# A change to a kernel

A Trainium2 kernel in raw Bass. Each change is traced through the code before it is run; then its result is given, and at the end why.

## The inputs

From the reference program:

~~~python
D_MODEL = 1024
BATCH = 1
SEQ = 1024
DEPTH = 1
DEC_BATCH = 8
DEC_SEQ = 4
PAST_LEN = 1024
PAGE_SIZE = 128
HEAD_DIM = 64
N_HEADS_A = D_MODEL // HEAD_DIM
D_ATTN = N_HEADS_A * HEAD_DIM
DILATED_BRANCHES = ((128, 1), (512, 4), (2048, 16))
MAX_WINDOW = max(w for w, _ in DILATED_BRANCHES)
BLK = 128
ATTN_SCALE = HEAD_DIM ** -0.5
N_BUCKETS = 32
MAX_EXACT = N_BUCKETS // 2
MAX_DISTANCE = MAX_WINDOW
SSM_HEAD_DIM = 64
N_HEADS_S = D_MODEL // SSM_HEAD_DIM
D_SSM = N_HEADS_S * SSM_HEAD_DIM
SSM_GROUPS = 2
D_STATE = 128
CONV_WIDTH = 4
CONV_DIM = D_SSM + 2 * SSM_GROUPS * D_STATE
SSD_CHUNK = 128
D_MIX = D_ATTN + D_SSM
D_IN_PROJ = 3 * D_ATTN + D_SSM + CONV_DIM + N_HEADS_S
D_FF = 4 * D_MODEL
EPS = 1e-6
kernel_name = 'hymba_dilated_ssd_decoder_step'
_drawn_inputs = setup_inputs
def setup_inputs(seed: int = 0) -> dict:
    key = jax.random.key(seed)
    ks = jax.random.split(key, 24)
    nrm = jax.random.normal
    win_buf = min(MAX_WINDOW, PAST_LEN)
    def gain(k, n):
        return 1.0 + 0.05 * nrm(k, (DEPTH, n), jnp.float32)
    dt0 = jnp.exp(jax.random.uniform(ks[12], (DEPTH, N_HEADS_S), jnp.float32, math.log(1e-3), math.log(1e-1)))
    return {
        'x_prompt': nrm(ks[0], (BATCH, SEQ, D_MODEL), jnp.float32),
        'x_sample': nrm(ks[1], (DEC_BATCH, DEC_SEQ, D_MODEL), jnp.float32),
        'cache_attn_k': nrm(ks[2], (DEPTH, DEC_BATCH, win_buf, N_HEADS_A, HEAD_DIM), jnp.float32),
        'cache_attn_v': nrm(ks[3], (DEPTH, DEC_BATCH, win_buf, N_HEADS_A, HEAD_DIM), jnp.float32),
        'state_conv': nrm(ks[4], (DEPTH, DEC_BATCH, CONV_WIDTH - 1, CONV_DIM), jnp.float32),
        'state_ssm': 0.1 * nrm(ks[5], (DEPTH, DEC_BATCH, N_HEADS_S, SSM_HEAD_DIM, D_STATE), jnp.float32),
        'norm_mix': gain(ks[6], D_MODEL),
        'w_in': nrm(ks[7], (DEPTH, D_MODEL, D_IN_PROJ), jnp.float32) * D_MODEL ** -0.5,
        'q_norm': gain(ks[8], HEAD_DIM),
        'k_norm': gain(ks[9], HEAD_DIM),
        'rel_bias': 0.5 * nrm(ks[10], (N_BUCKETS, N_HEADS_A), jnp.float32),
        'conv_w': nrm(ks[11], (DEPTH, CONV_WIDTH, CONV_DIM), jnp.float32) * CONV_WIDTH ** -0.5,
        'conv_b': 0.01 * nrm(ks[13], (DEPTH, CONV_DIM), jnp.float32),
        'dt_bias': dt0 + jnp.log(-jnp.expm1(-dt0)),
        'a_log': jnp.log(jax.random.uniform(ks[14], (DEPTH, N_HEADS_S), jnp.float32, 1.0, 16.0)),
        'd_skip': 1.0 + 0.1 * nrm(ks[15], (DEPTH, N_HEADS_S), jnp.float32),
        'ssm_norm': gain(ks[16], D_SSM),
        'w_out': nrm(ks[17], (DEPTH, D_MIX, D_MODEL), jnp.float32) * D_MIX ** -0.5,
        'norm_ffn': gain(ks[18], D_MODEL),
        'w_up': nrm(ks[19], (DEPTH, D_MODEL, D_FF), jnp.float32) * D_MODEL ** -0.5,
        'w_down': nrm(ks[20], (DEPTH, D_FF, D_MODEL), jnp.float32) * D_FF ** -0.5,
    }
def setup_inputs(seed=0):
    import zlib
    import numpy as np
    out = dict(_drawn_inputs(seed))
    spreads = {}
    factors = {'q_norm': 8.0, 'conv_b': 2.808}
    for name, (base, spread) in spreads.items():
        noise = np.random.default_rng([zlib.crc32(name.encode()), seed]).standard_normal(out[name].shape)
        drawn = base * np.exp(spread * noise) if base else spread * noise
        out[name] = jnp.asarray(drawn.astype(out[name].dtype))
    for name, factor in factors.items():
        out[name] = (out[name] * factor).astype(out[name].dtype)
    return out
~~~

## The kernel

This version passes the check below. Parts that the changes do not touch are left out, as marked.

~~~python
import math
from contextlib import ExitStack
from dataclasses import dataclass
import numpy as np
import concourse.bass as bass
from concourse import mybir
from concourse.alu_op_type import AluOpType as ALU
ACT = mybir.ActivationFunctionType
F32 = mybir.dt.float32
F32R = mybir.dt.float32r
AX = mybir.AxisListType.X
P = 128
D = 1024
KD = D // P
SEQ = 1024
NT = SEQ // P
NB_DEC, T_DEC = 8, 4
NS = NB_DEC * T_DEC
NTOK = SEQ + NS
NPAD = SEQ + P
PAST = 1024
HD = 64
NH = D // HD
NPAIR = NH // 2
XBC = 1536
NSTATE = 128
WIDTH = 4
DFF = 4 * D
EPS = 1e-6
QK_TILES, XBC_TILES, Z_TILES = 2 * KD, XBC // P, KD
# ... lines 31 to 34 left out
LMAX = PAST + T_DEC - 1
# ... lines 36 to 38 left out
NKEY = FAR + DENSE + T_DEC
VT = (FAR + DENSE) // P
NG = 3
TG = NTOK // NG
# ... lines 43 to 46 left out
C_IDENT, C_UPPER, C_LOWER, C_ONES, C_HEADONE = 0, P, 2 * P, 3 * P, 4 * P
C_UPPER_S, C_LOWER_S = 5 * P, 5 * P + NS
C_BMASK = C_LOWER_S + NS
C_BROW = C_BMASK + NB_DEC * NS
C_DIAG = C_BROW + NB_DEC
C_SEL = C_DIAG + D
C_END = C_SEL + T_DEC
def shape_constants():
    c = np.zeros((P, C_END), np.float32)
    r = np.arange(P)
    c[:, C_IDENT:C_IDENT + P] = np.eye(P)
    c[:, C_UPPER:C_UPPER + P] = r[:, None] <= r[None, :]
# ... lines 59 to 71 stand in the diff
    return c
def distance_constants():
    dist = LMAX - np.arange(LLEN)
    exact = NBUCKET // 2
    df = np.maximum(dist, 1).astype(np.float32)
    top = max(w for w, _ in BRANCHES)
    large = exact + (np.log(df / np.float32(exact)) / np.float32(math.log(top / exact))
                     * np.float32(NBUCKET - exact)).astype(np.int32)
    bucket = np.where(dist < exact, np.maximum(dist, 0), np.minimum(large, NBUCKET - 1))
    out = np.zeros((NBUCKET + 1, LLEN), np.float32)
    out[bucket, np.arange(LLEN)] = 1.0
    count = sum(((dist >= 0) & (dist <= w) & (dist % d == 0)).astype(np.int32) for w, d in BRANCHES)
    out[NBUCKET] = np.where(count > 0, np.log(np.maximum(count, 1)), NEG)
# ... lines 85 to 91 left out
        self.dram = dram
# ... lines 93 to 123 left out
    def c(self, start, width, rows=P):
        return self.const[0:rows, start:start + width]
# ... lines 126 to 131 left out
def skew_sample(kit, eng):
    dram = kit.dram
    table_of, rows = dram["table"].tensor, dram["bias_sample"].rearrange("(h t) c -> h t c", h=NH)
# ... lines 135 to 141 left out
class Ring:
    def __init__(self, kit, mem):
        def sb(n, d=F32):
            return mem.enter_context(kit.nc.sbuf_tensor(n, [P, 2, D], d))
        self.raw = sb("w_raw")
        self.hi, self.lo = (sb(n, F32R)[:].rearrange("p j (k m) -> p j k m", k=KD) for n in ("w_hi", "w_lo"))
        self.loaded = kit.sems("w_loaded", 2)
# ... lines 149 to 178 left out
V_ORDER = (0, 1, 3, 2)
DT_GROUP, V_PARTS = 2, 4
V_WIDTH = (VW, VW, VW + NH, VW)
NTT = NT + 1
def project(kit, small, ring, x_hi, x_lo, x_rinv, neg_a):
    nc, dram = kit.nc, kit.dram
# ... lines 185 to 188 left out
    with ExitStack() as mem:
        def sb(n, s, d=F32):
            return mem.enter_context(nc.sbuf_tensor(n, s, d))
# ... lines 192 to 211 left out
        acc = [mem.enter_context(nc.psum_tensor(f"proj_ps{j}", [P, 3 * 512], F32)) for j in range(2)]
# ... lines 213 to 220 left out
        dist_made, dist_copied, zeroed, q_scaled = (kit.sems(n) for n in ("dist_made", "dist_copied", "proj_zeroed",
# ... lines 222 to 233 left out
        with nc.Block() as block:
            @block.sync
            def _(sp):
# ... lines 237 to 271 left out
                for n, (o, t) in enumerate(items):
                    s, rows, g = n % 3, rows_of(t), V_ORDER[o]
# ... lines 274 to 345 left out
            def _(pe):
# ... lines 347 to 392 left out
                for g, (c, w) in enumerate(GROUPS):
# ... lines 394 to 396 left out
                    if g == 1:
                        for t in range(NTT):
                            rows = rows_of(t)
# ... lines 400 to 405 left out
                for n, (o, t) in enumerate(items):
                    rows, w = rows_of(t), V_WIDTH[o]
# ... lines 408 to 428 left out
            def _(act):
# ... lines 430 to 490 left out
                def keep_v(n):
                    o, t = items[n]
                    s, rows = n % 3, rows_of(t)
# ... lines 494 to 520 left out
            def _(dve):
# ... lines 522 to 569 left out
                def keep_dt(n):
                    t = items[n][1]
                    rows = rows_of(t)
# ... lines 573 to 608 left out
def weave(kit, block, opening, ring, x_hi, x_lo, x_rinv, neg_a):
    nc, dram = kit.nc, kit.dram
    score, piece = tick_table()
    FIRST, LAST = min(score), max(piece) + 2
    NX, NZ, BASE = XBC_TILES, Z_TILES, QK_TILES
    ND = NX + NZ
    UNITS = 3 * KD
# ... lines 616 to 629 left out
    total = sum(pe_cost(n) for n in range(FIRST, LAST + 1)) + 0.48 * UNITS * ND
# ... lines 631 to 677 left out
    with ExitStack() as mem:
        def sb(n, s, d=F32):
            return mem.enter_context(nc.sbuf_tensor(n, s, d))
# ... lines 681 to 692 left out
        half, th = sb("silu_half", [P, PRE]), sb("silu_tanh", [P, CONV])
        dta, cum_t = sb("ssd_dta", [P, NT, NH]), oT[:, 0:P]
        acc = mem.enter_context(nc.psum_tensor("dense_ps", [P, 3 * 512], F32))
        s_ps = mem.enter_context(nc.psum_tensor("att_s_ps", [P, 1024], F32))
        t_ps = [mem.enter_context(nc.psum_tensor(f"att_t_ps{j}", [P, 512], F32)) for j in range(2)]
# ... lines 698 to 760 left out
        def _(pool):
# ... lines 762 to 772 left out
            def keep_tail(d):
                pool.wait_ge(evicted, 3 * (d + 1))
                rows = pre[:, SEQ:PRE + T_DEC].rearrange("p (b t) -> p b t", b=NB_DEC + 1)
# ... lines 776 to 800 left out
        def _(pe):
# ... lines 802 to 861 left out
            steps = dta[:].rearrange("p n h -> p (n h)")
# ... lines 863 to 879 left out
        def _(dve):
# ... lines 881 to 911 left out
            def evict(d):
                dve.wait_ge(ring.made, BASE + d + 1)
                if d < NX:
# ... lines 915 to 918 left out
                    for g, (c, w) in enumerate(GROUPS):
                        wp = min(w, SEQ - c)
                        mv = dve.tensor_tensor(pre[:, WIDTH - 1 + c:WIDTH - 1 + c + wp], bank(acc, c, wp),
                                               x_rinv[:, c:c + wp], ALU.mult)
                        if wp < w:
                            mv = dve.tensor_tensor(sample(pre)[:, :, WIDTH - 1:],
# ... lines 925 to 985 left out
        def _(act):
# ... lines 987 to 1035 left out
            def store_feat(d):
                if d < NX:
                    rows = dram["xbc"][d * P:(d + 1) * P, :]
# ... lines 1039 to 1042 left out
                else:
                    rows = dram["z"][(d - NX) * P:(d - NX + 1) * P, :]
                    for g, (c, w) in enumerate(GROUPS if d == ND - 1 else ((0, NTOK),)):
                        act.wait_ge(activated, d + g + 1)
                        act.dma_start(rows[:, c:c + w], half[:, c:c + w]).then_inc(feat_stored, 16)
# ... lines 1048 to 1052 left out
            act.activation(cum_t, pv_ps[:, 3 * P:4 * P], ACT.Copy).then_inc(opening.sums_kept, 1)
            act.wait_ge(opening.sums_kept, 1)
            act.dma_start(dram["cum_rows"], cum_t).then_inc(opening.rows_stored, 16)
            act.activation(opening.cum[:].rearrange("p n h -> p (n h)"), pv_ps[:, 0:P], ACT.Copy).then_inc(opening.sums_kept, 1)
            act.activation(opening.decays[:].rearrange("p s n h -> p (s n h)"), pv_ps[:, 0:3 * P],
                           ACT.Exp).then_inc(opening.sums_kept, 1)
            for n in range(FIRST - 1, END + 1):
# ... lines 1060 to 1068 left out
                if n >= 0 and h < NH:
                    if n % TICKS == 1:
                        cast_k(h)
                        cast_q(h, slice(0, HD))
                    if n % TICKS == 2:
                        cast_q(h, slice(HD, P))
# ... lines 1075 to 1106 left out
class Opening:
    def __init__(self, kit, mem):
        def sb(n, s):
            return mem.enter_context(kit.nc.sbuf_tensor(n, s, F32))
# ... lines 1111 to 1116 stand in the diff
            return mem.enter_context(kit.nc.sbuf_tensor(n, s, F32))
# ... lines 1118 to 1123 stand in the diff
        sp.dma_start(self.w_raw[:, u % 2, :], dram["w_out"][o, :, s * D:(s + 1) * D]).then_inc(self.w_loaded[u % 2], 16)
    def load_a(self, sp, dram, k):
        sp.dma_start(self.stage[:, k % 3, 0:SEQ], dram["mix"][k * P:(k + 1) * P, :]).then_inc(self.a_loaded[k % 3], 16)
    def load(self, sp, dram):
# ... lines 1128 to 1133 stand in the diff
            self.load_a(sp, dram, k)
KP = 2
# ... lines 1136 to 1139 left out
def mixers(kit, block, opening, woven, ahead, skip, y_all, y_sums):
    nc, dram = kit.nc, kit.dram
    R = NH * T_DEC
# ... lines 1143 to 1145 left out
    with ExitStack() as mem:
        def sb(n, s, d=F32):
            return mem.enter_context(nc.sbuf_tensor(n, s, d))
        def ps(n, w):
            return mem.enter_context(nc.psum_tensor(n, [P, w], F32))
        dt, cum, decays = opening.dt, opening.cum, opening.decays
        zT, b_tok = sb("ssd_z", [P, KD, P]), sb("ssd_btok", [P, 2 * P])
        q_all, bias, bias_new = sb("sa_q", [P, NPAIR, NS]), sb("sa_bias", [R, NKEYS]), sb("sa_biasnew", [R, T_DEC])
        low, den, rden = sb("sa_min", [R, 1]), sb("sa_den", [R, 1]), sb("sa_rden", [P, 1])
        xdt, xw, xbc_odd = sb("ssd_xdt", [P, D]), sb("ssd_xw", [P, D]), sb("ssd_xbc1", [P, XBC_TILES, P])
# ... lines 1156 to 1159 left out
        y_even, cb, y_odd, mixm_odd = sb("ssd_y0", [P, D]), sb("ssd_cb", [P, 2, P]), sb("ssd_y1", [P, D]), sb("ssd_m1", [P, NH, P])
        mixm, xbc, y = (mixm_even, mixm_odd), (xbc_even, xbc_odd), (y_even, y_odd)
# ... lines 1162 to 1164 left out
        new_stack, state = sb("sa_vnew", [P, D], F32R), sb("ssd_state", [P, D])
        skipped, own = sb("ssd_skip", [P, KD, P]), sb("sa_own", [P, D])
        sq = skipped
        oT = ahead.oT
        x_ps, in_ps, off_ps = (ps(f"ssd_{n}", 512) for n in ("xturn", "in", "off"))
        s_ps = ps("sa_s", 1024)
        misc_ps, y_ps, t_ps = ps("ssd_misc", 512), ps("ssd_yturn", 512), ps("sa_t", 512)
        OUT = 448
        mixed = Mixed()
        loaded, rows_loaded = kit.sems("ssd_loaded", 2), kit.sems("ssd_rows", 2)
        z_loaded = kit.sems("ssd_zloaded")
        (zeroed, x_turned, bcb_made, x_kept, xdt_made, xw_made, btok_kept, cb_masked,
         seg_low, seg_exp, mix_made, in_made, off_made, y_scaled, y_summed, y_turned, skip_made, y_skipped,
# ... lines 1178 to 1191 left out
        mixed.k_used, mixed.in_made, mixed.y_turned, mixed.mix_made = k_used, in_made, y_turned, mix_made
# ... lines 1193 to 1196 left out
        def heads(ap):
            return ap.rearrange("p (h c) -> p h c", c=HD)
        def per_head(ap, w=HD):
            return ap.unsqueeze(2).broadcast_to([P, ap.shape[1], w])
        def half(g):
# ... lines 1202 to 1277 left out
        def _(pe):
# ... lines 1279 to 1301 left out
            def sample_values(b, t):
# ... lines 1303 to 1314 left out
                first, second = (high_by_low, stacked) if t == VT - 1 else (stacked, high_by_low)
# ... lines 1316 to 1441 left out
        def _(pool):
            def place(b):
                if b:
                    pool.wait_ge(k_used, KB * b)
                for h in range(2):
                    if b or h:
                        pool.wait_ge(placed, 2 * b + h)
                    rows = q_diag[h * HD:(h + 1) * HD]
# ... lines 1450 to 1473 left out
            def sum_squares(n):
                by_group = sq[:].rearrange("p (g f) t -> p g f t", g=2)
# ... lines 1476 to 1602 left out
        def _(dve):
# ... lines 1604 to 1682 left out
            def keep_out(b):
                dve.wait_ge(gathered, b + 1)
                dve.tensor_copy(oT[:, :, b * T_DEC:(b + 1) * T_DEC],
                                t_ps[:, OUT:OUT + KD * T_DEC].rearrange("p (f t) -> p f t", f=KD)).then_inc(o_kept, 1)
# ... lines 1687 to 1733 left out
def outward(kit, block, mixed, ahead, spent, neg_a, skip, gain, gain_ffn, h, y_sums):
    nc, dram = kit.nc, kit.dram
    sums, sq = y_sums[:, 0, :], y_sums[:, 1, :]
    QS = KD * KD
    PIECES = [7 + KD * (i // 3) + (0, 3, 6)[i % 3] for i in range(2 * NB_DEC)]
    OFF_AT = {q: i // 2 for i, q in enumerate(PIECES) if i % 2 == 0}
    STATE_AT = {q: i // 2 for i, q in enumerate(PIECES) if i % 2 == 1}
# ... lines 1741 to 1743 left out
    with ExitStack() as mem:
        def sb(n, s, d=F32):
            return mem.enter_context(nc.sbuf_tensor(n, s, d))
        w_raw, stage, oT, xbc, zT, dt = ahead.w_raw, ahead.stage, ahead.oT, ahead.xbc, ahead.zT, ahead.dt
        with ExitStack() as early:
# ... lines 1749 to 1761 stand in the diff
        yT = h[:, :, SEQ:NTOK]
# ... lines 1763 to 1772 stand in the diff
        with ExitStack() as early:
            in_ps, off_ps = (early.enter_context(nc.psum_tensor(f"ss_{n}", [P, D], F32)) for n in ("in", "off"))
# ... lines 1775 to 1781 stand in the diff
        x_loaded, part_stored = kit.sems("wo_x", 3), kit.sems("part_stored", 3)
        a_hi_made, a_lo_made, as_made, a_used, b_used = (kit.sems(f"mix_{n}") for n in ("hi", "lo", "sample", "used", "bused"))
# ... lines 1784 to 1786 left out
        ys_squared, ys_summed, ys_floored, ys_rooted, ys_scaled, ys_hi, ys_lo = (kit.sems(f"ys_{n}") for n in (
# ... lines 1788 to 1790 left out
        (dta_made, x_turned, bc_made, sums_made, kept, cb_masked, steps_made, seg_made, seg_exp, mix_made, xdt_made,
         xw_made, in_made, in_kept, zeroed, owned, off_made, off_summed, state_made, total_made, total_exp, decayed,
         updated, y_turned, finish) = (kit.sems(f"ss_{n}") for n in (
             "dta_done", "xturned", "bc", "sums", "kept", "cbm", "stepsd", "segd", "sege", "mixd", "xdtd", "xwd",
             "ind", "ink", "zero", "owned", "offd", "offs", "std", "totm", "tote", "dec", "upd", "yturned", "finish"))
        x_hi_made, x_lo_made = kit.sems("ffn_xhi"), kit.sems("ffn_xlo")
        ffn_summed, ffn_rooted, ffn_inverted, eps_set = (kit.sems(f"ffn_{n}") for n in ("summed", "rooted", "inverted", "eps"))
        retired = kit.retired
        spent.close()
        kit.open_part(primed=True)
        f_loaded, f_hi_made, f_split, f_used = (kit.sems(f"wf_{n}", 2) for n in ("loaded", "hi", "split", "used"))
        up_made, relued, r_squared, r_hi_made, r_split = (kit.sems(f"ff_{n}", 2) for n in ("up", "relu", "sq", "hi", "split"))
        down_made, f_added, y_stored = kit.sems("ff_down", 2), kit.sems("ff_added", 2), kit.sems("ff_stored")
        acc = [acc_b, acc_a]
# ... lines 1805 to 1812 stand in the diff
                    body(i, n)
                for n in range(2):
# ... lines 1815 to 1818 left out
        def _(pool):
            skip_x, sum_squares = mixed.pool_tail
            pool.wait_ge(mixed.k_used, mixed.scores)
            for u in range(2 * KD):
# ... lines 1823 to 1828 left out
                elif u >= 2:
# ... lines 1830 to 1854 left out
        def _(sp):
# ... lines 1856 to 1867 left out
            def load_state(b):
                if b >= 3:
                    sp.wait_ge(state_stored[b % 3], 16 * (b // 3))
                sp.dma_start(state[:, b % 3, :], dram["state_in"][b]).then_inc(state_loaded[b % 3], 16)
            for k in range(3, KD):
                sp.wait_ge(a_lo_made, k - 2)
                ahead.load_a(sp, dram, k)
                if k == 4:
                    sp.wait_ge(mixed.gated, mixed.chunks)
                    sp.wait_ge(mixed.in_made, 2 * mixed.chunks)
# ... lines 1878 to 1881 left out
            for q in range(QS):
# ... lines 1883 to 1888 left out
                if q - 5 in STATE_AT and STATE_AT[q - 5] + 3 < NB_DEC:
                    load_state(STATE_AT[q - 5] + 3)
# ... lines 1891 to 1917 left out
        def _(pe):
# ... lines 1919 to 1931 left out
                if k == KD - 1 and o < KD - 1 and NG - 1 in groups:
                    mm.then_inc(w_used, 1)
# ... lines 1934 to 1957 stand in the diff
            pe.wait_ge(mixed.y_summed, 2 * mixed.chunks)
            pe.wait_ge(mixed.state_summed, 2 * mixed.chunks)
# ... lines 1960 to 1967 left out
                if k == 5:
                    norm_sums(last)
# ... lines 1970 to 1992 stand in the diff
                else:
                    if q == 0:
                        pe.wait_ge(as_made, 2)
                    step(q, (2,))
                if q == KD:
# ... lines 1998 to 2016 stand in the diff
                pe.wait_ge(w_split, u + 1)
                for k in range(KD):
# ... lines 2019 to 2027 left out
                                           stop=(k == KD - 1 and wt is w_lo))
                return mm
# ... lines 2030 to 2040 stand in the diff
            pe.wait_ge(ys_lo, 1)
# ... lines 2042 to 2047 left out
            def chunk(i, first):
                for f in range(FT):
# ... lines 2050 to 2059 left out
                    for k in range(KD):
                        if first and f == 0:
                            pe.wait_ge(x_lo_made, k + 1)
                            if k == KD - 3:
                                pe.wait_ge(summed, KD - 1)
                                for c, w in GROUPS:
                                    mm = pe.matmul(bank(acc[1], c, w), kit.c(C_ONES, P), sums[:, c:c + w],
# ... lines 2067 to 2096 left out
        def _(act):
            def cast_a(k):
                act.wait_ge(a_loaded[k % 3], 16 * (k // 3 + 1))
                act.activation(m_hi[:, k, 0:SEQ], stage[:, k % 3, 0:SEQ], ACT.Copy).then_inc(a_hi_made, 1)
            square = mixed.act_tail
            act.wait_ge(mixed.k_used, mixed.scores)
            act.wait_ge(mixed.in_made, 2 * mixed.chunks - 2)
            act.wait_ge(mixed.mix_made, 4 * mixed.chunks)
# ... lines 2105 to 2114 left out
            act.wait_ge(mixed.o_kept, NB_DEC)
            act.activation(m_hi[:, :, SEQ:NTOK], oT[:], ACT.Copy).then_inc(as_made, 1)
# ... lines 2117 to 2138 stand in the diff
                act.wait_ge(a_used, k + 1)
                act.wait_ge(y_scaled, k + 1)
                act.activation(m_hi[:, k, 0:SEQ], h[:, k, 0:SEQ], ACT.Copy).then_inc(b_hi_made, 1)
            for k in range(KD):
                cast_b(k)
                if k == 3:
                    act.wait_ge(finish, 5)
                    act.activation(sq_s[:], yT, ACT.Square).then_inc(ys_squared, 1)
            act.wait_ge(ys_floored, 2)
            act.activation(root_s[:], root_s[:], ACT.Sqrt).then_inc(ys_rooted, 1)
            act.wait_ge(ys_scaled, 1)
            act.activation(m_hi[:, :, SEQ:NTOK], yT, ACT.Copy).then_inc(ys_hi, 1)
            for j in range(3):
                act.wait_ge(state_stored[j], 16 * len(range(j, NB_DEC, 3)))
# ... lines 2153 to 2157 left out
            def cast_x(k):
                act.wait_ge(b_used, k + 1)
                act.activation(m_hi[:, k, :], h[:, k, :], ACT.Copy, scale=gain_ffn[:, k:k + 1]).then_inc(x_hi_made, 1)
# ... lines 2161 to 2169 left out
            act.activation(grouped(rinv), in_banks(acc[1]), ACT.Sqrt, bias=eps[:], scale=1.0 / D).then_inc(ffn_rooted, 1)
            act.wait_ge(kit.primed, kit.primes)
            with act.Fori(0, NFC) as i:
                for f in range(FT):
# ... lines 2174 to 2181 left out
                    act.activation(r_hi[:, f, :], r_sq[:, j, :], ACT.Copy).then_inc(r_hi_made[j], 1)
# ... lines 2183 to 2189 left out
        def _(dve):
# ... lines 2191 to 2198 left out
            def evict(o):
# ... lines 2200 to 2204 left out
                for c, w in GROUPS:
                    dve.tensor_tensor(stage[:, o % 3, c:c + w], stage[:, o % 3, c:c + w], bank(acc_a, c, w),
# ... lines 2207 to 2234 stand in the diff
                dve.wait_ge(y_rooted, k // (KD // 2) + 1)
                dve.scalar_tensor_tensor(out=h[:, k, 0:SEQ], in0=h[:, k, 0:SEQ], scalar=gain[:, k:k + 1],
# ... lines 2237 to 2252 left out
            split_a(6)
            split_a(7)
# ... lines 2255 to 2315 stand in the diff
                              ALU.add).then_inc(ys_floored, 1)
            dve.wait_ge(ys_floored, 1)
            dve.reciprocal(root_s[:], root_s[:]).then_inc(ys_floored, 1)
            dve.wait_ge(ys_rooted, 1)
            for k in range(KD):
                mv = dve.scalar_tensor_tensor(out=h[:, k, SEQ:NTOK], in0=h[:, k, SEQ:NTOK], scalar=gain[:, k:k + 1],
                                              in1=root_s[:, k // (KD // 2), :], op0=ALU.mult, op1=ALU.mult)
            mv.then_inc(ys_scaled, 1)
            dve.wait_ge(ys_hi, 1)
            dve.tensor_tensor(m_lo[:, :, SEQ:NTOK], yT, m_hi[:, :, SEQ:NTOK].bitcast(F32),
                              ALU.subtract).then_inc(ys_lo, 1)
            def add_square(o):
# ... lines 2328 to 2330 left out
                dve.tensor_tensor(sums, sums, sq, ALU.add).then_inc(summed, 1)
            def add_part(o):
# ... lines 2333 to 2337 left out
                dve.tensor_tensor(grouped(h[:, o, :]), grouped(h[:, o, :]), in_banks(acc_of(o)),
                                  ALU.add).then_inc(added, 1)
# ... lines 2340 to 2358 left out
            with dve.Fori(0, NFC) as i:
# ... lines 2360 to 2369 left out
                for o in range(KD):
# ... lines 2371 to 2374 left out
                    dve.tensor_tensor(grouped(h[:, o, :]), grouped(h[:, o, :]), in_banks(acc[j]), ALU.add).then_inc(f_added[j], 1)
# ... lines 2376 to 2379 left out
def build(nc, dram):
    with ExitStack() as stack:
        kit = Kit(nc, stack, dram)
# ... lines 2383 to 2401 left out
        ahead = Ahead(kit, stack, ahead_sems)
        second = kit.open_part()
# ... lines 2404 to 2414 left out
def lay_out(a):
    f = {k: np.asarray(v) for k, v in a.items()}
    w_in = f["w_in"][0]
    q, k, v, z, xbc, dt = np.split(w_in, [D, 2 * D, 3 * D, 4 * D, 4 * D + XBC], axis=1)
# ... lines 2419 to 2457 left out
    arrays, dram = {}, {}
    for name, a in lay_out(inputs).items():
        arrays[f"in_{name}"] = a
        dram[name] = nc.dram_tensor(f"in_{name}", a.shape, F32, kind="ExternalInput").ap()
    for name, shape in _OUTS.items():
        dram[name] = nc.dram_tensor(f"out_{name}", shape, F32, kind="ExternalOutput").ap()
    for name, shape in _SCRATCH.items():
        dram[name] = nc.dram_tensor(f"tmp_{name}", shape, F32).ap()
# ... lines 2466 to 2482 left out
    return tuple(np.ascontiguousarray(o) for o in outs)
~~~

## The check

Each version is built for the chip and then run in the instruction-level simulator with its race detector on. The run must end, and the outputs must be finite and agree with the reference within bounds. A version can fail by a data race, a semaphore race, a deadlock, NaN or inf, wrong values, a read of memory that it has not written, or a refusal by the build. The simulator fills memory that was never written with NaN and refuses most reads of bytes that still belong to an earlier tile.

## Change 1, to the kernel above

~~~diff
--- before.py
+++ after.py
@@ -59,13 +59,13 @@
     c[:, C_LOWER:C_LOWER + P] = r[:, None] > r[None, :]
     c[:, C_ONES:C_ONES + P] = 1.0
     c[:, C_HEADONE:C_HEADONE + P] = r[:, None] // HD == r[None, :] // HD
-    s = np.arange(NS)
-    same = s[:, None] // T_DEC == s[None, :] // T_DEC
-    c[:NS, C_UPPER_S:C_UPPER_S + NS] = same & (s[:, None] <= s[None, :])
-    c[:NS, C_LOWER_S:C_LOWER_S + NS] = same & (s[:, None] > s[None, :])
+    s, rs = np.arange(NS), r % NS
+    same = rs[:, None] // T_DEC == s[None, :] // T_DEC
+    c[:, C_UPPER_S:C_UPPER_S + NS] = same & (rs[:, None] <= s[None, :])
+    c[:, C_LOWER_S:C_LOWER_S + NS] = same & (rs[:, None] > s[None, :])
     for b in range(NB_DEC):
         c[:, C_BMASK + b * NS:C_BMASK + (b + 1) * NS] = (s // T_DEC == b)[None, :]
-        c[:NS, C_BROW + b] = s // T_DEC == b
+        c[:, C_BROW + b] = rs // T_DEC == b
     ht = r % (NH * T_DEC)
     c[:, C_DIAG:C_DIAG + D] = ht[:, None] // T_DEC == np.arange(D)[None, :] // HD
     c[:, C_SEL:C_SEL + T_DEC] = ht[:, None] % T_DEC == np.arange(T_DEC)[None, :]
@@ -1111,6 +1111,9 @@
         self.dt, self.cum, self.decays = sb("ssd_dt", [P, NT, NH]), sb("ssd_cum", [P, NT, NH]), sb("ssd_decays", [P, 3, NT, NH])
         self.dt_loaded, self.dta_made, self.sums_made, self.sums_kept, self.rows_stored = (
             kit.sems(f"ssd_{n}") for n in ("dtloaded", "dtadone", "sums", "sumskept", "rowsstored"))
+QUARTERS = P // NS
+HQ = NH // QUARTERS
+WQ = HQ * HD
 class Ahead:
     def __init__(self, kit, mem, sems):
         def sb(n, s):
@@ -1118,6 +1121,7 @@
         self.w_raw, self.stage = sb("wo_raw", [P, 2, D]), sb("stage", [P, 3, NTOK])
         self.oT = sb("sa_oT", [P, NPAIR, NS])
         self.xbc, self.zT, self.dt = sb("ss_xbc", [P, XBC_TILES, NS]), sb("ss_z", [P, KD, NS]), sb("ss_dt", [NS, NH])
+        self.dt_quarters = sb("ss_dt4", [P, HQ])
         self.w_loaded, self.a_loaded, self.loaded = sems
     def load_w(self, sp, dram, u):
         o, s = u % KD, u // KD
@@ -1128,6 +1132,9 @@
         sp.dma_start(self.xbc[:], dram["xbc"][:, SEQ:NTOK].rearrange("(f p) t -> p f t", p=P)).then_inc(self.loaded, 16)
         sp.dma_start(self.zT[:], dram["z"][:, SEQ:NTOK].rearrange("(f p) t -> p f t", p=P)).then_inc(self.loaded, 16)
         sp.dma_start(self.dt[:], dram["dt"][SEQ:NTOK, :]).then_inc(self.loaded, 16)
+        for j in range(QUARTERS):
+            sp.dma_start(self.dt_quarters[j * NS:(j + 1) * NS, :],
+                         dram["dt"][SEQ:NTOK, j * HQ:(j + 1) * HQ]).then_inc(self.loaded, 16)
         for k in range(2):
             self.load_w(sp, dram, k)
         for k in range(3):
@@ -1749,13 +1756,14 @@
             def sb(n, s, d=F32):
                 return early.enter_context(nc.sbuf_tensor(n, s, d))
             state = sb("ss_state", [P, 3, D])
-            x_tok, xdt, xw = sb("ss_x", [NS, D]), sb("ss_xdt", [NS, D]), sb("ss_xw", [NS, D])
+            x_tok, xdt, xw = sb("ss_x", [P, WQ]), sb("ss_xdt", [P, WQ]), sb("ss_xw", [P, WQ])
         def sb(n, s, d=F32):
             return mem.enter_context(nc.sbuf_tensor(n, s, d))
         r_hi, r_sq = sb("r_hi", [P, FT, NTOK], F32R), sb("r_sq", [P, 2, NTOK])
-        off_sum, eps, root_s = sb("ss_offsum", [NS, D]), sb("ffn_eps", [P, 1]), sb("ys_root", [P, 2, NS])
-        decays, dta = sb("ss_decays", [NS, 2, NH]), sb("ss_dta", [NS, NH])
-        total, c_own = sb("ss_total", [P, 2, NH]), sb("ss_cown", [P, 2, 2, NS])
+        eps, root_s = sb("ffn_eps", [P, 1]), sb("ys_root", [P, 2, NS])
+        decays, dta, dta_own = sb("ss_decays", [P, 2, HQ]), sb("ss_dta", [NS, NH]), sb("ss_dtaown", [NS, NB_DEC, NH])
+        total, c_own = sb("ss_total", [P, NB_DEC, NH]), sb("ss_cown", [P, 2, 2, NS])
+        steps, y, skipped = sb("ss_steps", [NS, NH, NS]), sb("ss_y", [P, WQ]), sb("ss_skip", [P, KD, NS])
         w_hi, w_lo = sb("wo_hi", [P, 2, KD, P], F32R), sb("wo_lo", [P, 2, KD, P], F32R)
         m_split = sb("mix_split", [P, KD, 2, NTOK], F32R)
         m_hi, m_lo = m_split[:, :, 0, :], m_split[:, :, 1, :]
@@ -1763,10 +1771,8 @@
         with ExitStack() as early:
             def sb(n, s, d=F32):
                 return early.enter_context(nc.sbuf_tensor(n, s, d))
-            sq_s, b_tok, cb = sb("ys_sq", [P, KD, NS]), sb("ss_btok", [NS, 2 * P]), sb("ss_cb", [NS, 2, NS])
-            steps, mixm = sb("ss_steps", [NS, NH, NS]), sb("ss_m", [NS, NH, NS])
-            y, skipped = sb("ss_y", [NS, D]), sb("ss_skip", [P, KD, NS])
-            b_own, row_own = sb("ss_bown", [NS, 2, 2 * P]), sb("ss_rown", [NS, 2, P])
+            sq_s, b_tok, cb = sb("ys_sq", [P, KD, NS]), sb("ss_btok", [P, P]), sb("ss_cb", [P, NS])
+            b_own, mixm = sb("ss_bown", [P, 2, P]), sb("ss_m", [P, HQ, NS])
         r_lo = mem.enter_context(nc.sbuf_tensor("r_lo", [P, FT, NTOK], F32R))
         relu = stage[:, 0:2, :]
         acc_a = mem.enter_context(nc.psum_tensor("wo_psa", [P, 3 * 512], F32))
@@ -1775,7 +1781,7 @@
             misc_ps = early.enter_context(nc.psum_tensor("ss_misc", [P, 512], F32))
         acc_b = mem.enter_context(nc.psum_tensor("wo_psb", [P, 3 * 512], F32))
         ys_ps = mem.enter_context(nc.psum_tensor("ys_ps", [P, 512], F32))
-        TOTAL = 384
+        TOTAL = 512
         def acc_of(o):
             return acc_a if o % 2 else acc_b
         w_loaded, a_loaded, loaded = ahead.w_loaded, ahead.a_loaded, ahead.loaded
@@ -1805,8 +1811,12 @@
         rinv = y_sums[:, 1, :]
         def heads(ap):
             return ap.rearrange("p (h c) -> p h c", h=NH)
-        def per_head(ap, rows, w=HD):
-            return ap.unsqueeze(2).broadcast_to([rows, NH, w])
+        def per_head(ap, rows, w=HD, n=NH):
+            return ap.unsqueeze(2).broadcast_to([rows, n, w])
+        def quarter(j):
+            return slice(j * NS, (j + 1) * NS)
+        def quarter_heads(ap):
+            return ap.rearrange("p (h c) -> p h c", h=HQ)
         def further_tiles(eng, body):
             with eng.Fori(0, NFC - 1) as i:
                 for n in range(2, 2 * FT):
@@ -1934,24 +1944,24 @@
             def carried(b):
                 pe.wait_ge(owned, b + 1)
                 pe.wait_ge(state_loaded[b % 3], 16 * (b // 3 + 1))
-                if b:
-                    pe.wait_ge(off_summed, b)
-                    pe.wait_ge(total_exp, b)
-                pe.matmul(misc_ps[:, TOTAL:TOTAL + NH], row_own[:, b % 2, :], dta[:], start=True,
-                          stop=True).then_inc(total_made, 1)
-                for g in range(2):
-                    mm = pe.matmul(off_ps[0:NS, g * 512:(g + 1) * 512], c_own[:, b % 2, g, :],
-                                   state[:, b % 3, g * 512:(g + 1) * 512], start=True, stop=True)
+                if b == 0:
+                    pe.wait_ge(seg_exp, 1)
+                for j in range(QUARTERS):
+                    mm = pe.matmul(off_ps[quarter(j), 0:WQ], c_own[:, b % 2, j // 2, :],
+                                   state[:, b % 3, j * WQ:(j + 1) * WQ], start=(b == 0), stop=(b == NB_DEC - 1))
                 mm.then_inc(off_made, 1)
-            def grown(b):
-                if b:
+            def grown(b, second):
+                if second:
+                    pe.wait_ge(state_made, 2 * b + 1)
+                elif b:
                     pe.wait_ge(updated, b)
                 else:
                     pe.wait_ge(in_kept, 1)
                     pe.wait_ge(xw_made, 1)
-                for g in range(2):
-                    mm = pe.matmul(in_ps[:, g * 512:(g + 1) * 512], b_own[:, b % 2, g * P:(g + 1) * P],
-                                   xw[:, g * 512:(g + 1) * 512], start=True, stop=True)
+                    pe.wait_ge(total_exp, 1)
+                for j in (second, 2 + second):
+                    mm = pe.matmul(in_ps[:, j * WQ:(j + 1) * WQ], b_own[quarter(j), b % 2, :], xw[quarter(j), :],
+                                   start=True, stop=True)
                 mm.then_inc(state_made, 1)
             turn_y, sample_gather, norm_sums = mixed.pe_tail
             last = mixed.chunks - 1
@@ -1970,23 +1980,31 @@
             pe.wait_ge(mixed.y_skipped, 2 * mixed.chunks)
             pe.wait_ge(mixed.o_kept, NB_DEC)
             pe.wait_ge(mixed.norm_kept, mixed.chunks)
-            pe.wait_ge(loaded, 48)
-            for f in range(KD):
-                mm = pe.transpose(in_ps[0:NS, f * P:(f + 1) * P], xbc[:, f, :], kit.c(C_IDENT, P))
+            pe.wait_ge(loaded, 112)
+            for half in range(2):
+                for j in range(QUARTERS):
+                    mm = pe.matmul(in_ps[quarter(j), half * P:(half + 1) * P], xbc[:, 2 * j + half, :], kit.c(C_IDENT, P),
+                                   start=True, stop=True)
             mm.then_inc(x_turned, 1)
-            for g in range(2):
-                pe.transpose(misc_ps[0:NS, g * P:(g + 1) * P], xbc[:, KD + g, :], kit.c(C_IDENT, P))
-            for g in range(2):
-                mm = pe.matmul(misc_ps[0:NS, 2 * P + g * NS:2 * P + (g + 1) * NS], xbc[:, KD + g, :],
-                               xbc[:, KD + 2 + g, :], start=True, stop=True)
+            for j in range(QUARTERS):
+                pe.matmul(misc_ps[quarter(j), 0:P], xbc[:, KD + j // 2, :], kit.c(C_IDENT, P), start=True, stop=True)
+            for j in range(QUARTERS):
+                mm = pe.matmul(misc_ps[quarter(j), P:P + NS], xbc[:, KD + j // 2, :], xbc[:, KD + 2 + j // 2, :],
+                               start=True, stop=True)
             mm.then_inc(bc_made, 1)
             pe.wait_ge(dta_made, 1)
             for s, m in enumerate((C_UPPER_S, C_LOWER_S)):
-                mm = pe.matmul(off_ps[0:NS, 512 + s * NH:512 + (s + 1) * NH], kit.c(m, NS, NS), dta[:], start=True, stop=True)
+                for j in range(QUARTERS):
+                    mm = pe.matmul(off_ps[quarter(j), 512 + s * HQ:512 + (s + 1) * HQ], kit.c(m, NS, NS),
+                                   dta[:, j * HQ:(j + 1) * HQ], start=True, stop=True)
             mm.then_inc(sums_made, 1)
-            pe.wait_ge(steps_made, 1)
-            pe.matmul(off_ps[0:NS, 0:512], kit.c(C_LOWER_S, NS, NS), steps[:].rearrange("p h t -> p (h t)"),
-                      start=True, stop=True).then_inc(seg_made, 1)
+            pe.wait_ge(steps_made, 2)
+            for j in range(QUARTERS):
+                mm = pe.matmul(off_ps[quarter(j), 0:HQ * NS], kit.c(C_LOWER_S, NS, NS),
+                               steps[:, j * HQ:(j + 1) * HQ, :].rearrange("p h t -> p (h t)"), start=True, stop=True)
+            mm.then_inc(seg_made, 1)
+            pe.matmul(in_ps[:, TOTAL:TOTAL + NB_DEC * NH], kit.c(C_ONES, P, NS), dta_own[:].rearrange("p b h -> p (b h)"),
+                      start=True, stop=True).then_inc(total_made, 1)
             for q in range(QS):
                 if q >= KD:
                     step(q)
@@ -1998,19 +2016,21 @@
                     pe.wait_ge(mix_made, 1)
                     pe.wait_ge(xdt_made, 1)
                     pe.wait_ge(kept, 3)
-                    for f in range(NH):
-                        mm = pe.matmul(in_ps[0:NS, f * HD:(f + 1) * HD], mixm[:, f, :], xdt[:, f * HD:(f + 1) * HD],
-                                       start=True, stop=True)
+                    for f in range(HQ):
+                        for j in range(QUARTERS):
+                            mm = pe.matmul(in_ps[quarter(j), f * HD:(f + 1) * HD], mixm[quarter(j), f, :],
+                                           xdt[quarter(j), f * HD:(f + 1) * HD], start=True, stop=True)
                     mm.then_inc(in_made, 1)
                 if q in OFF_AT:
                     carried(OFF_AT[q])
                 if q in STATE_AT:
-                    grown(STATE_AT[q])
+                    grown(STATE_AT[q], 0)
+                if q - 1 in STATE_AT:
+                    grown(STATE_AT[q - 1], 1)
                 if q == TURN_AT:
                     pe.wait_ge(finish, 3)
-                    pe.wait_ge(total_exp, NB_DEC)
-                    for f in range(KD):
-                        mm = pe.transpose(misc_ps[:, f * NS:(f + 1) * NS], y[:, f * P:(f + 1) * P], kit.c(C_IDENT, NS, NS))
+                    for half in range(2):
+                        mm = pe.transpose(misc_ps[:, half * P:(half + 1) * P], y[:, half * P:(half + 1) * P], kit.c(C_IDENT, P))
                     mm.then_inc(y_turned, 1)
             def products(o, groups):
                 u = KD + o
@@ -2030,11 +2050,9 @@
             pe.wait_ge(finish, 4)
             pe.wait_ge(updated, NB_DEC)
             products(0, (0, 1))
-            pe.wait_ge(ys_squared, 1)
-            for f in range(KD):
-                g = f // (KD // 2)
-                mm = pe.matmul(ys_ps[:, g * NS:(g + 1) * NS], kit.c(C_ONES, P), sq_s[:, f, :],
-                               start=(f % (KD // 2) == 0), stop=(f % (KD // 2) == KD // 2 - 1))
+            pe.wait_ge(ys_squared, 3)
+            for g in range(2):
+                mm = pe.matmul(ys_ps[:, g * NS:(g + 1) * NS], kit.c(C_ONES, P), sq_s[:, g * (KD // 2), :], start=True, stop=True)
             mm.then_inc(ys_summed, 1)
             pe.wait_ge(half_evicted, 3 * KD)
             products(1, (0, 1))
@@ -2117,22 +2135,18 @@
             cast_a(6)
             cast_a(7)
             act.wait_ge(x_turned, 1)
-            act.activation(x_tok[:], in_ps[0:NS, :], ACT.Copy).then_inc(kept, 1)
+            act.activation(x_tok[:], in_ps[:, 0:WQ], ACT.Copy).then_inc(kept, 1)
             act.wait_ge(sums_made, 1)
-            act.activation(decays[:].rearrange("p s h -> p (s h)"), off_ps[0:NS, 512:512 + 2 * NH], ACT.Exp).then_inc(kept, 1)
+            act.activation(decays[:].rearrange("p s h -> p (s h)"), off_ps[:, 512:512 + 2 * HQ], ACT.Exp).then_inc(kept, 1)
             act.wait_ge(seg_made, 1)
-            act.activation(mixm[:].rearrange("p h t -> p (h t)"), off_ps[0:NS, 0:512], ACT.Exp).then_inc(seg_exp, 1)
+            act.activation(mixm[:].rearrange("p h t -> p (h t)"), off_ps[:, 0:HQ * NS], ACT.Exp).then_inc(seg_exp, 1)
             act.wait_ge(bc_made, 1)
-            act.activation(b_tok[:], misc_ps[0:NS, 0:2 * P], ACT.Copy).then_inc(kept, 1)
+            act.activation(b_tok[:], misc_ps[:, 0:P], ACT.Copy).then_inc(kept, 1)
+            act.wait_ge(total_made, 1)
+            act.activation(total[:].rearrange("p b h -> p (b h)"), in_ps[:, TOTAL:TOTAL + NB_DEC * NH], ACT.Exp).then_inc(total_exp, 1)
             for g in range(2):
                 act.activation(y_sums[:, g, 0:SEQ], y_sums[:, g, 0:SEQ], ACT.Sqrt).then_inc(y_rooted, 1)
             for b in range(NB_DEC):
-                act.wait_ge(total_made, b + 1)
-                if b >= 2:
-                    act.wait_ge(decayed, b - 1)
-                if b == 0:
-                    act.wait_ge(cb_masked, 1)
-                act.activation(total[:, b % 2, :], misc_ps[:, TOTAL:TOTAL + NH], ACT.Exp).then_inc(total_exp, 1)
                 act.wait_ge(updated, b + 1)
                 act.dma_start(dram["ssm_s"][b], state[:, b % 3, :]).then_inc(state_stored[b % 3], 16)
             def cast_b(k):
@@ -2207,28 +2221,20 @@
                                       ALU.add).then_inc(half_evicted, 1)
             def own_rows(b):
                 if b >= 2:
-                    dve.wait_ge(state_made, b - 1)
+                    dve.wait_ge(state_made, 2 * (b - 1))
                 if b == 0:
                     dve.wait_ge(kept, 3)
                 dve.tensor_tensor(c_own[:, b % 2], xbc[:, KD + 2:KD + 4, :],
                                   kit.c(C_BMASK + b * NS, NS).unsqueeze(1).broadcast_to([P, 2, NS]), ALU.mult)
-                own = kit.c(C_BROW + b, 1, NS)
-                dve.tensor_tensor(b_own[:, b % 2, :], b_tok[:], own.broadcast_to([NS, 2 * P]), ALU.mult)
-                dve.tensor_tensor(row_own[:, b % 2, :], kit.c(C_ONES, P, NS), own.broadcast_to([NS, P]),
+                dve.tensor_tensor(b_own[:, b % 2, :], b_tok[:], kit.c(C_BROW + b, 1).broadcast_to([P, P]),
                                   ALU.mult).then_inc(owned, 1)
-            def take_off(b):
+            def decay(b):
+                dve.wait_ge(total_exp, 1)
                 dve.wait_ge(off_made, b + 1)
-                if b == 0:
-                    dve.wait_ge(zeroed, 1)
-                else:
-                    dve.wait_ge(off_summed, b)
-                dve.tensor_tensor(off_sum[:], off_sum[:], off_ps[0:NS, :], ALU.add).then_inc(off_summed, 1)
-            def decay(b):
-                dve.wait_ge(total_exp, b + 1)
-                dve.tensor_tensor(heads(state[:, b % 3, :]), heads(state[:, b % 3, :]), per_head(total[:, b % 2, :], P),
+                dve.tensor_tensor(heads(state[:, b % 3, :]), heads(state[:, b % 3, :]), per_head(total[:, b, :], P),
                                   ALU.mult).then_inc(decayed, 1)
             def update(b):
-                dve.wait_ge(state_made, b + 1)
+                dve.wait_ge(state_made, 2 * (b + 1))
                 dve.wait_ge(decayed, b + 1)
                 dve.tensor_tensor(state[:, b % 3, :], state[:, b % 3, :], in_ps[:], ALU.add).then_inc(updated, 1)
             def scale(k):
@@ -2255,61 +2261,67 @@
             keep_norm(last)
             dve.wait_ge(as_made, 1)
             dve.tensor_tensor(m_lo[:, :, SEQ:NTOK], oT[:], m_hi[:, :, SEQ:NTOK].bitcast(F32), ALU.subtract).then_inc(as_made, 1)
-            dve.memset(off_sum[:], 0.0).then_inc(zeroed, 1)
             dve.memset(eps[:], EPS).then_inc(eps_set, 1)
-            dve.wait_ge(loaded, 48)
+            dve.wait_ge(loaded, 112)
             dve.tensor_tensor(dta[:], dt[:], neg_a[0:NS, :], ALU.mult).then_inc(dta_made, 1)
             dve.wait_ge(dta_made, 1)
             dve.tensor_tensor(steps[:], kit.c(C_UPPER_S, NS, NS).unsqueeze(1).broadcast_to([NS, NH, NS]),
                               per_head(dta[:], NS, NS), ALU.mult).then_inc(steps_made, 1)
+            dve.tensor_tensor(dta_own[:], dta[:].unsqueeze(1).broadcast_to([NS, NB_DEC, NH]),
+                              per_head(kit.c(C_BROW, NB_DEC, NS), NS, NH, NB_DEC), ALU.mult).then_inc(steps_made, 1)
             dve.wait_ge(kept, 2)
-            dve.tensor_tensor(heads(xdt[:]), heads(x_tok[:]), per_head(dt[:], NS), ALU.mult).then_inc(xdt_made, 1)
+            dve.tensor_tensor(quarter_heads(xdt[:]), quarter_heads(x_tok[:]), per_head(ahead.dt_quarters[:], P, HD, HQ),
+                              ALU.mult).then_inc(xdt_made, 1)
             dve.wait_ge(kept, 3)
-            dve.tensor_tensor(cb[:], misc_ps[0:NS, 2 * P:2 * P + 2 * NS].rearrange("p (g t) -> p g t", g=2),
-                              kit.c(C_UPPER_S, NS, NS).unsqueeze(1).broadcast_to([NS, 2, NS]),
-                              ALU.mult).then_inc(cb_masked, 1)
+            dve.tensor_tensor(cb[:], misc_ps[:, P:P + NS], kit.c(C_UPPER_S, NS), ALU.mult).then_inc(cb_masked, 1)
             dve.wait_ge(cb_masked, 1)
             dve.wait_ge(seg_exp, 1)
-            for g in range(2):
-                mv = dve.tensor_tensor(mixm[:, g * NH // 2:(g + 1) * NH // 2, :], mixm[:, g * NH // 2:(g + 1) * NH // 2, :],
-                                       cb[:, g, :].unsqueeze(1).broadcast_to([NS, NH // 2, NS]), ALU.mult)
-            mv.then_inc(mix_made, 1)
+            dve.tensor_tensor(mixm[:], mixm[:], cb[:].unsqueeze(1).broadcast_to([P, HQ, NS]), ALU.mult).then_inc(mix_made, 1)
             dve.wait_ge(xdt_made, 1)
-            dve.tensor_tensor(heads(xw[:]), heads(xdt[:]), per_head(decays[:, 1, :], NS), ALU.mult).then_inc(xw_made, 1)
+            dve.tensor_tensor(quarter_heads(xw[:]), quarter_heads(xdt[:]), per_head(decays[:, 1, :], P, HD, HQ),
+                              ALU.mult).then_inc(xw_made, 1)
             own_rows(0)
             for q in range(KD - 1, QS):
                 if q % KD == KD - 1 and q < QS - 1:
                     evict(q // KD)
                 if q == KD:
                     dve.wait_ge(in_made, 1)
-                    dve.tensor_copy(y[:], in_ps[0:NS, :]).then_inc(in_kept, 1)
+                    dve.tensor_copy(y[:], in_ps[:, 0:WQ]).then_inc(in_kept, 1)
                     dve.tensor_tensor(skipped[:], xbc[:, 0:KD, :], skip[:].unsqueeze(2).broadcast_to([P, KD, NS]),
                                       ALU.mult)
                 if q in SCALE_AT:
                     scale(SCALE_AT[q])
                 if q in OFF_AT:
                     b = OFF_AT[q]
-                    take_off(b)
                     if b + 1 < NB_DEC:
                         own_rows(b + 1)
                     decay(b)
                 if q in STATE_AT:
                     update(STATE_AT[q])
                 if q == max(STATE_AT):
-                    dve.wait_ge(off_summed, NB_DEC)
-                    dve.tensor_tensor(heads(off_sum[:]), heads(off_sum[:]), per_head(decays[:, 0, :], NS),
+                    dve.wait_ge(off_made, NB_DEC)
+                    dve.wait_ge(in_made, 1)
+                    dve.tensor_tensor(quarter_heads(xdt[:]), quarter_heads(off_ps[:, 0:WQ]), per_head(decays[:, 0, :], P, HD, HQ),
                                       ALU.mult).then_inc(finish, 1)
                     dve.wait_ge(finish, 1)
                     dve.wait_ge(in_kept, 1)
-                    dve.tensor_tensor(y[:], y[:], off_sum[:], ALU.add).then_inc(finish, 2)
+                    dve.tensor_tensor(y[:], y[:], xdt[:], ALU.add).then_inc(finish, 2)
                 if q == TURN_AT:
                     dve.wait_ge(y_turned, 1)
-                    dve.tensor_tensor(yT, misc_ps[:, 0:KD * NS].rearrange("p (f t) -> p f t", f=KD), skipped[:],
-                                      ALU.add).then_inc(finish, 1)
+                    for half in range(2):
+                        mv = dve.tensor_tensor(yT[:, half:KD:2, :], misc_ps[:, half * P:(half + 1) * P].rearrange("p (j t) -> p j t", j=QUARTERS),
+                                               skipped[:, half:KD:2, :], ALU.add)
+                    mv.then_inc(finish, 1)
                     dve.wait_ge(finish, 4)
                     dve.tensor_tensor(yT, yT, zT[:], ALU.mult).then_inc(finish, 1)
             for k in range(KD):
                 split_b(k)
+                if k == 4:
+                    by_group = sq_s[:].rearrange("p (g f) t -> p g f t", g=2)
+                    dve.wait_ge(ys_squared, 1)
+                    dve.tensor_tensor(by_group[:, :, 0:2], by_group[:, :, 0:2], by_group[:, :, 2:4], ALU.add).then_inc(ys_squared, 1)
+                    dve.wait_ge(ys_squared, 2)
+                    dve.tensor_tensor(by_group[:, :, 0], by_group[:, :, 0], by_group[:, :, 1], ALU.add).then_inc(ys_squared, 1)
             evict(KD - 1)
             dve.wait_ge(ys_summed, 1)
             dve.tensor_scalar(root_s[:].rearrange("p g t -> p (g t)"), ys_ps[:, 0:2 * NS], 2.0 / D, EPS, ALU.mult,
~~~

### Trace

1. The diff, hunk by hunk.
 - Constants: `C_UPPER_S`, `C_LOWER_S` and `C_BROW` now fill all 128 rows through `rs = r % NS`.
 - `QUARTERS = 4`, `HQ = 4`, `WQ = 256`; new `dt_quarters` and four more DMAs on `loaded`.
 - SBUF: `x_tok`, `xdt`, `xw`, `y` become [128, 256]. `off_sum` and `row_own` go, `dta_own` and an eight-batch `total` come, and `steps`, `y`, `skipped` move from the later `early` to `mem`.
 - `TOTAL` becomes 512 and is used in `in_ps`; helpers `quarter`, `quarter_heads`.
 - PE: `carried` accumulates in `off_ps`; `grown` is split in two; x, B, cb, sums, seg and intra-chunk matmuls go by quarter, total is one matmul; `ys_squared` wait is 3.
 - ACT: one total Exp, kept ahead of the loop.
 - DVE: `own_rows`, `decay`, finish, yT and the sum of squares change; `take_off` goes.

2. Constants. Row 33 has rs=1, so its masks repeat row 1. `kit.c(C_LOWER_S, NS, NS)` still sees rows 0 to 31. `kit.c(C_UPPER_S, NS)` on 128 rows masks every quarter by s<=t. The columns previously zero below row 32 are now filled, and the new 128-row readers want exactly that.

3. Is `dt_quarters` complete before use? Old loads gave 3*16=48; four more give 7*16=112. Both printed waiters, PE and DVE, ask 112, the full total, so no partial count can pass. Quarter j receives tokens 0..31, heads 4j..4j+3, matching `xdt`'s [128,4,64] view. Closed.

4. Layout of x. `in_ps[quarter(j), half*P:...]` takes tile 2j+half, so quarter j holds features 256j..256j+255 in columns 0..255, bank 0. At the end `y[:, half*P:...]` is transposed into `misc_ps` with column j*32+t; `yT[:, half:KD:2, :]` is tiles half, half+2, half+4, half+6, hence tile 2j+half. Both halves agree.

5. Do start flags destroy live sums in `off_ps`? Seg writes columns 0..127 of bank 0; ACT reads them and raises `seg_exp`; `carried(0)` waits `seg_exp` 1. Then `start=(b == 0)` clears quadrant j of bank 0. The Trainium skill's PSUM page says a start clears one bank by the quadrants written, so the four quarters are independent. Batches 1..7 add with no start; nothing printed writes bank 0 of `off_ps` between. The sums sit in bank 1, already copied. `c_own` is masked to batch b, so other rows add zero. DVE reads after `off_made` 8. The accumulation replaces `off_sum` correctly.

6. Is total safe in `in_ps`? The matmul fills columns 512..639, bank 1, after `steps_made` 2 (steps, then `dta_own`, both DVE). ACT reads them once and raises `total_exp`. The intra-chunk matmul touches only 0..255. `grown(0,0)` with j=2 reaches column 512 but waits `total_exp` 1. Column b*16+h is the sum of dta in batch b, which `total[:, b, :]` needs.

7. Row tiles. `grown(b,0)` uses j=0 (bank 0, rows 0) and j=2 (bank 1, rows 64). `grown(b,1)` uses j=1 and j=3, after `state_made >= 2b+1`. So two row tiles never meet in one bank there. The intra-chunk matmul has row tile j and column tile j, all in bank 0 but different quadrants; the skill's measured collision is bank by quadrant, so this holds. Start partitions 0, 32, 64, 96 are legal tile positions.

8. Counts. `own_rows(2)` waits `state_made` 2: both calls of `grown(0)`. `own_rows(7)` waits 12: `grown(5)` ends at 12, freeing slot 1. `update(0)` waits 2, `update(7)` 16. `c_own[b%2]` was last read by `carried(b-2)`; `decay(b-2)` already waited `off_made` b-1 on DVE. Closed.

9. Deadlock? PIECES are 7,10,13,15,18,21,23,26,...,45,47. DVE at q=15 runs `evict(1)` and then `update(1)`, needing `grown(1,1)`, which PE issues at q=16 after `step(16)`. Any accumulator wait in that step is met by the eviction that DVE already issued. At q=47 the same holds, with the second half at 48 < 64. Weight splits come from the pool, which printed lines do not tie to `updated`. ACT's total Exp precedes its `updated` waits, so no cycle arises.

10. Finish. `xdt` is overwritten at q=47 after `in_made` 1, its PE reader. `finish` runs 1, 3, 4, 5; PE waits 3 before transposing, and `misc_ps` was last read for `b_tok` and cb, ordered through `kept` 3 and `mix_made`. `acc_b` and `ys_ps` overlay `in_ps` and `off_ps`: `products(0)` waits `finish` 4 and `updated` 8, after the last reads.

11. Sum of squares. ACT raises `ys_squared` to 1; DVE at k=4 adds f0+f2 and f1+f3, waits 2, adds these, giving 3. PE waits 3 and reads tiles 0 and 4. ACT needs `finish` 5, issued before the split loop. No cycle, and the two incrementers are chained.

12. DVE operands. Every tensor starts at partition 0, one PSUM input each. `per_head(kit.c(C_BROW, NB_DEC, NS), NS, NH, NB_DEC)` is [32,8,16], like `dta_own`. Legal.

13. Space and overlays. The first early set shrinks to 15 KiB, below `r_hi` plus `r_sq`. In `mem`, 4096 bytes of `off_sum` are replaced by 2048+1024+1024 of `steps`, `y`, `skipped`; the rest grows 800 bytes (`dta_own` 512, `total` +384, `decays` -96), and `Ahead` grows 16. So `w_hi` and `m_split` shift about 816 bytes over former mixer memory. The mixer layout lines are partly left out, so neither the total nor the neighbours can be formed; this stays open.

14. Weighing. No printed line yields a failure. The riskiest new access is the eight-batch accumulation in `off_ps`, closed by `pe.wait_ge(seg_exp, 1)` with `start=(b == 0)` and by `dve.wait_ge(off_made, NB_DEC)`. The residual doubt is the shifted overlay. The forecast is that it passes.

Verdict before the run: it passes the check (chance of passing: 72 in 100).

### Result

The version passed the check. It also gave the right result on a Trainium2 chip.

## Why change 1 passed

A near version failed with a data race:

~~~text
PsumBankConflict: PSUM bank conflict (core 0): PE WRITE(ss_in) and the earlier PE WRITE(ss_in) both use PSUM bank 3, partitions 0-31, and nothing orders them: the earlier instruction is PE instruction #5816 and engine PE is only synchronized with PE instructions through #5797. PSUM collision: two Tensor Engine matmuls from different row tiles (stationary operands at SBUF partitions 0 and 32, tiling mode 32x128) write the same PSUM bank quadrant (partitions 0-127 and 0-127) without ordering. The PE array runs different row tiles of one tiling mode concurrently; on trn2 this is NRT error 1004 (PSUM_COLLISION) at 4 or more fp32 columns per matmul and silently wrong sums at 1-2 columns.
[cut]
~~~

From that version to this one (the hunks that bear on the fault; 2 others are left out):

~~~diff
--- before.py
+++ after.py
@@ -1951,6 +1951,8 @@
                                    state[:, b % 3, j * WQ:(j + 1) * WQ], start=(b == 0), stop=(b == NB_DEC - 1))
                 mm.then_inc(off_made, 1)
-            def grown(b):
-                if b:
+            def grown(b, second):
+                if second:
+                    pe.wait_ge(state_made, 2 * b + 1)
+                elif b:
                     pe.wait_ge(updated, b)
                 else:
@@ -1958,5 +1960,5 @@
                     pe.wait_ge(xw_made, 1)
                     pe.wait_ge(total_exp, 1)
-                for j in range(QUARTERS):
+                for j in (second, 2 + second):
                     mm = pe.matmul(in_ps[:, j * WQ:(j + 1) * WQ], b_own[quarter(j), b % 2, :], xw[quarter(j), :],
                                    start=True, stop=True)
@@ -2023,12 +2025,11 @@
                     carried(OFF_AT[q])
                 if q in STATE_AT:
-                    grown(STATE_AT[q])
+                    grown(STATE_AT[q], 0)
+                if q - 1 in STATE_AT:
+                    grown(STATE_AT[q - 1], 1)
                 if q == TURN_AT:
                     pe.wait_ge(finish, 3)
                     for half in range(2):
-                        for j in range(QUARTERS):
-                            f = 2 * j + half
-                            mm = pe.matmul(misc_ps[:, f * NS:(f + 1) * NS], y[quarter(j), half * P:(half + 1) * P],
-                                           kit.c(C_IDENT + j * NS, NS)[quarter(j), :], start=True, stop=True)
+                        mm = pe.transpose(misc_ps[:, half * P:(half + 1) * P], y[:, half * P:(half + 1) * P], kit.c(C_IDENT, P))
                     mm.then_inc(y_turned, 1)
             def products(o, groups):
@@ -2234,5 +2235,5 @@
                                   ALU.mult).then_inc(decayed, 1)
             def update(b):
-                dve.wait_ge(state_made, b + 1)
+                dve.wait_ge(state_made, 2 * (b + 1))
                 dve.wait_ge(decayed, b + 1)
                 dve.tensor_tensor(state[:, b % 3, :], state[:, b % 3, :], in_ps[:], ALU.add).then_inc(updated, 1)
~~~

The easiest place to break is `grown`. `b_own[quarter(j), b % 2, :]` gives row tile j, while `in_ps[:, j * WQ:(j + 1) * WQ]` puts quarters 0 and 1 in the first bank of `in_ps` and quarters 2 and 3 in the second, each over all 128 partitions. The rule is in the message and in the Trainium skill's PSUM page: different row tiles of one tiling mode may not write one bank and quadrant unordered.

The passing version issues `for j in (second, 2 + second)`, so each call meets each bank once. The second call starts with `pe.wait_ge(state_made, 2 * b + 1)`. The next batch waits `updated`, behind `dve.wait_ge(state_made, 2 * (b + 1))`.

The near version ran `for j in range(QUARTERS)` with no wait between. The message names two PE writes to `ss_in`, row tiles at 0 and 32, partitions 0-127: of the printed writes only quarters 0 and 1 in `grown` fit.

The near version's turn likewise wrote `misc_ps` from `y[quarter(j), ...]`, four row tiles in one bank. That hazard is not run, since the message stops at `ss_in`; one `pe.transpose` per half removes it.

The trace in hindsight. Step 7 decided it: it placed quarters 0 and 2 of the first call in different banks, left 1 and 3 to the second call, and named the wait `state_made >= 2b+1`. It did not state the return from `grown(b,1)` to the next batch, which `updated` orders. The turn is a 128-row transpose in this version, so it has no row tiles to order.

The counts hold: 112 on `loaded`, `state_made` 12 before `own_rows(7)`, `finish` 1, 3, 4, 5, and 800 + 16 bytes.

Step 9 leaned on left-out lines for the accumulator and pool waits, and step 13 on the left-out mixer layout. The pass settles both for the simulator, and the chip run gave the right result.

To carry over. When a matmul is split into K=32 row tiles, list the bank and quadrants each tile writes, and look for a completion wait or an explicit drain between any two different row tiles of one tiling mode that share a bank and quadrant.
